# A change to a kernel

A Trainium2 kernel in raw Bass. Each change is traced through the code before it is run; then its result is given, and at the end why.

## The inputs

From the reference program:

~~~python
D_MODEL = 1024
BATCH = 1
SEQ = 256
DEPTH = 1
N_META = 16
RMS_EPS = 1e-6
N_HEADS = 16
HEAD_DIM = 64
ATTN_WIDTH = N_HEADS * HEAD_DIM
ROT_DIM = HEAD_DIM // 4
ROPE_THETA = 500000.0
IDX_HEADS = 8
IDX_DIM = 64
IDX_ROT_DIM = IDX_DIM // 4
TOPK_KEYS_MAX = 256
Q_BLOCK = 128
SSM_INNER = 2 * D_MODEL
SSM_HEAD_DIM = 64
SSM_HEADS = SSM_INNER // SSM_HEAD_DIM
SSM_GROUPS = 4
SSM_STATE = 128
CONV_WIDTH = 4
CONV_CH = SSM_INNER + 2 * SSM_GROUPS * SSM_STATE
CHUNK = 128
N_EXPERTS = 32
TOP_K = 4
EXPERT_FF = D_MODEL
SWIGLU_LIMIT = 7.0
SWIGLU_ALPHA = 1.702
N_BRANCH = 2
IN_SPLITS = (ATTN_WIDTH, ATTN_WIDTH, ATTN_WIDTH, IDX_HEADS * IDX_DIM, IDX_DIM, IDX_HEADS, SSM_INNER, SSM_INNER, SSM_GROUPS * SSM_STATE, SSM_GROUPS * SSM_STATE, SSM_HEADS, N_BRANCH * D_MODEL)
IN_WIDTH = sum(IN_SPLITS)
kernel_name = "hybrid_dsa_ssd_moe_block"
_drawn_inputs = setup_inputs
def setup_inputs(seed: int = 0) -> dict:
    key = jax.random.key(seed)
    ks = jax.random.split(key, 21)
    def nrm(k, shape, scale):
        return jax.random.normal(k, shape, jnp.float32) * scale
    dt0 = jnp.exp(jax.random.uniform(ks[6], (DEPTH, SSM_HEADS), jnp.float32) * (math.log(0.1) - math.log(0.001)) + math.log(0.001))
    return {
        'x': nrm(ks[0], (BATCH, SEQ, D_MODEL), 1.0),
        'meta_tokens': nrm(ks[1], (N_META, D_MODEL), 1.0),
        'norm1_g': 1.0 + nrm(ks[2], (DEPTH, D_MODEL), 0.05),
        'w_in': nrm(ks[3], (DEPTH, D_MODEL, IN_WIDTH), D_MODEL ** -0.5),
        'conv_w': nrm(ks[4], (DEPTH, CONV_WIDTH, CONV_CH), CONV_WIDTH ** -0.5),
        'conv_b': nrm(ks[5], (DEPTH, CONV_CH), 0.02),
        'dt_bias': dt0 + jnp.log(-jnp.expm1(-dt0)),
        'a_log': jnp.log(jax.random.uniform(ks[7], (DEPTH, SSM_HEADS), jnp.float32, 1.0, 16.0)),
        'd_skip': 1.0 + nrm(ks[8], (DEPTH, SSM_HEADS), 0.1),
        'ssm_norm_g': 1.0 + nrm(ks[9], (DEPTH, SSM_INNER), 0.05),
        'w_o_attn': nrm(ks[10], (DEPTH, ATTN_WIDTH, D_MODEL), ATTN_WIDTH ** -0.5),
        'w_o_ssm': nrm(ks[11], (DEPTH, SSM_INNER, D_MODEL), SSM_INNER ** -0.5),
        'w_out': nrm(ks[12], (DEPTH, D_MODEL, D_MODEL), D_MODEL ** -0.5),
        'norm2_g': 1.0 + nrm(ks[13], (DEPTH, D_MODEL), 0.05),
        'w_router': nrm(ks[14], (DEPTH, D_MODEL, N_EXPERTS), D_MODEL ** -0.5),
        'b_router': nrm(ks[15], (DEPTH, N_EXPERTS), 0.01),
        'w_gate_up': nrm(ks[16], (DEPTH, N_EXPERTS, D_MODEL, 2 * EXPERT_FF), D_MODEL ** -0.5),
        'b_gate_up': nrm(ks[17], (DEPTH, N_EXPERTS, 2 * EXPERT_FF), 0.02),
        'w_down': nrm(ks[18], (DEPTH, N_EXPERTS, EXPERT_FF, D_MODEL), EXPERT_FF ** -0.5),
        'b_down': nrm(ks[19], (DEPTH, N_EXPERTS, D_MODEL), 0.02),
        'final_g': 1.0 + nrm(ks[20], (D_MODEL,), 0.05),
    }
def setup_inputs(seed=0):
    import zlib
    import numpy as np
    out = dict(_drawn_inputs(seed))
    spreads = {}
    factors = {'b_gate_up': 5.693, 'b_down': 6.619}
    for name, (base, spread) in spreads.items():
        noise = np.random.default_rng([zlib.crc32(name.encode()), seed]).standard_normal(out[name].shape)
        drawn = base * np.exp(spread * noise) if base else spread * noise
        out[name] = jnp.asarray(drawn.astype(out[name].dtype))
    for name, factor in factors.items():
        out[name] = (out[name] * factor).astype(out[name].dtype)
    return out
~~~

## The kernel

This version passes the check below. Parts that the changes do not touch are left out, as marked.

~~~python
import math
import numpy as np
import concourse.bass as bass
from concourse import mybir
F32 = mybir.dt.float32
BF16 = mybir.dt.bfloat16
I32 = mybir.dt.int32
U32 = mybir.dt.uint32
ALU = mybir.AluOpType
ACT = mybir.ActivationFunctionType
AX = mybir.AxisListType
P = 128
D = 1024
SEQ = 256
N_META = 16
T_ALL = N_META + SEQ
RT = SEQ // P
KD = D // P
HEADS, HD = 16, 64
IDX_HEADS = 8
ROT = HD // 4
HALF = ROT // 2
ROPE_THETA = 500000.0
TOPK_KEYS = 64
SSM_INNER = 2 * D
SSM_HEADS = 32
GROUPS = 4
GH = SSM_HEADS // GROUPS
CONV_W = 4
CONV_TILES = (SSM_INNER + 2 * GROUPS * P) // P
EXPERTS = 32
TOP_K = 4
FF = D
LIMIT = 7.0
ALPHA = 1.702
EPS = 1e-6
SLOTS = 64
OVERFLOW_MAX = SEQ * TOP_K // SLOTS
# ... lines 39 to 44 stand in the diff
C_KI, C_Z, C_X, C_DT, C_GATE = 3584, 3656, 5704, 8776, 8808
BLOCKS = (["S"] + [f"X{i}" for i in range(6)] + [f"Z{i}" for i in range(4)] + ["QI", "K0", "K1", "V0", "V1", "Q0", "Q1"]
          + ["G2", "G3"] + [f"OS{i}" for i in range(4)] + ["G0", "G1", "OA0", "OA1", "WO0", "WO1"])
GATE_ORDER = (2, 3, 0, 1)
PAIRS = HEADS // 2
NB = {name: n for n, name in enumerate(BLOCKS)}
RING = 5
NORM_ORDER = (0, RT, 1)
K_ORDER = (1, 0) + tuple(range(2, KD))
SLOT = KD * 512
S_COLS = KD * 104
GU_PARTS = 2
DN_PARTS = 1
def constants():
    part = np.arange(P)[:, None]
    free = np.arange(P)[None, :]
    inv = np.exp(np.float32(-math.log(ROPE_THETA)) * np.arange(HALF, dtype=np.float32) / np.float32(HALF)).astype(np.float32)
    ang = np.arange(T_ALL, dtype=np.float32)[:, None] * inv[None, :]
    table = np.concatenate([np.cos(ang), np.sin(ang)], axis=1).astype(np.float32)
    rope = np.zeros((P, 3, ROT), np.float32)
    rope[:, 0] = table[N_META:N_META + P]
    rope[:, 1] = table[N_META + P:]
    rope[:N_META, 2] = table[:N_META]
    block = np.arange(1, 4)[:, None]
    parts = {
        "ident": (part == free),
        "tri_le": (part <= free),
        "tri_lt": (part < free),
        "ones": np.ones((P, P)),
        "slots": np.tile((SLOTS * np.arange(4)[:, None] + free % SLOTS).reshape(1, -1), (P, 1)),
        "causal": (free <= part),
        "causal_neg": np.where(free <= part, 0.0, MASKED),
        "experts": np.tile(np.arange(EXPERTS), (P, 1)),
        "row_expert": part % EXPERTS,
        "rope": rope.reshape(P, -1),
        "codes": np.tile((EXPERTS * block + np.arange(EXPERTS)[None, :]).reshape(1, -1), (P, 1)),
        "thresholds": np.tile((SLOTS * block + 0 * np.arange(EXPERTS)[None, :]).reshape(1, -1), (P, 1)),
        "turns": np.tile(np.arange(OVERFLOW_MAX), (P, 1)),
    }
    at, where = 0, {}
    for name, a in parts.items():
        where[name] = (at, at + a.shape[1])
        at += a.shape[1]
    return np.concatenate([a.astype(np.float32) for a in parts.values()], axis=1), where
def build(nc, x, meta_tokens, norm1_g, w_small, w_blocks, conv_w, conv_b, dt_bias, a_log, d_skip, ssm_norm_g,
          norm2_g, w_router, b_router, w_gate_up, b_gate_up, w_down, b_down, final_g, out):
    table, where = constants()
    const_dram = nc.inline_tensor(table, name="const_table")
    def mem(name, cols, dt=F32):
        return nc.alloc_sbuf_tensor(name, [P, cols], dt)
# ... lines 95 to 100 left out
    weights = mem("weights", (RING + 1) * SLOT)
    last_slot = weights[:, RING * SLOT:]
# ... lines 103 to 107 left out
    stat = mem("stat", 64)
# ... lines 109 to 223 left out
    for e, parts in HELD.items():
        for kind, i in parts:
            held[e, kind, i] = [free_gu.pop(0)] if kind == "gu" else [arena[:, 6144:7168], late[:, 3072:4096]]
    held_gu = [key for key in held if key[1] == "gu"]
    held_dn = [key for key in held if key[1] == "dn"]
# ... lines 229 to 231 left out
    def wslot(name):
        n = NB[name] % RING
        return split(weights[:, n * SLOT:n * SLOT + (S_COLS if name == "S" else SLOT)], KD)
    gu_chunk = [split(weights[:, 0:4 * SLOT], KD)[:, k, :] for k in range(KD)]
    dn_chunk = [weights[:, 4 * SLOT + D * k:4 * SLOT + D * (k + 1)] for k in range(4)] \
        + [last_slot[:, D * k:D * (k + 1)] for k in range(4)]
    def sem(name):
        return nc.alloc_semaphore(name)
    const_in, rows_in, vec_in, late_in = sem("const_in"), sem("rows_in"), sem("vec_in"), sem("late_in")
    x_in = [sem(f"x_in{t}") for t in range(RT + 1)]
    slot_in = [sem(f"slot_in{i}") for i in range(RING)]
    cols_ps, cols_ok = sem("cols_ps"), sem("cols_ok")
    sq1, rstd1, xn_ok, xnT_ps, hnT_ok = sem("sq1"), sem("rstd1"), sem("xn_ok"), sem("xnT_ps"), sem("hnT_ok")
    small_ps, small_ok = sem("small_ps"), sem("small_ok")
    zeroed = sem("zeroed")
    dt_dve, dt_act, acs_ps = sem("dt_dve"), sem("dt_act"), sem("acs_ps")
    conv_ps, conv_ok, xbc_ok = sem("conv_ps"), sem("conv_ok"), sem("xbc_ok")
    dve_chain, act_chain, pool_chain = sem("dve_chain"), sem("act_chain"), sem("pool_chain")
    xrow_ps, xrow_ok, bcb_ps, brow_ok, cbm_ok = sem("xrow_ps"), sem("xrow_ok"), sem("bcb_ps"), sem("brow_ok"), sem("cbm_ok")
    abc_ps, arg_ok, exp_ok, decay_ok = sem("abc_ps"), sem("arg_ok"), sem("exp_ok"), sem("decay_ok")
    pool_x = sem("pool_x")
    z_ps, tanh_ok, z_used = sem("z_ps"), sem("tanh_ok"), sem("z_used")
    state_ps, state_ok = sem("state_ps"), sem("state_ok")
    yd_ps, yo_ps, y_read = sem("yd_ps"), sem("yo_ps"), sem("y_read")
    y_ok, ysq_ok, yn_ok, yT_ps, ssmT_ok = sem("y_ok"), sem("ysq_ok"), sem("yn_ok"), sem("yT_ps"), sem("ssmT_ok")
    proj_ps, proj_ok = sem("proj_ps"), sem("proj_ok")
    kmeta_ps, kmeta_ok = sem("kmeta_ps"), sem("kmeta_ok")
    rope_ok = sem("rope_ok")
    turn_ps, turn_ok = sem("turn_ps"), sem("turn_ok")
    idx_ps, relu_ok, relu_used, score_ok = sem("idx_ps"), sem("relu_ok"), sem("relu_used"), sem("score_ok")
    mask_ok = sem("mask_ok")
    gate_ps, gate_ok = sem("gate_ps"), sem("gate_ok")
    s_ps, s_ok, exp_s_ok, prob_ok, pT_ps, pT_ok, pv_ps = (sem(n) for n in (
        "s_ps", "s_ok", "exp_s_ok", "prob_ok", "pT_ps", "pT_ok", "pv_ps"))
    attnT_ok = sem("attnT_ok")
    os_ps, os_ok, oa_ps, u_ok, uT_ps, uT_act, uT_dve, wo_ps, h2_ok = (sem(n) for n in (
        "os_ps", "os_ok", "oa_ps", "u_ok", "uT_ps", "uT_act", "uT_dve", "wo_ps", "h2_ok"))
    sq2, rstd2, hn2_ok, hn2T_ps = sem("sq2"), sem("rstd2"), sem("hn2_ok"), sem("hn2T_ps")
    logit_ps, negv_ok, e4_ok, dense_ok, route_ps, route_ok = (sem(n) for n in (
        "logit_ps", "negv_ok", "e4_ok", "dense_ok", "route_ps", "route_ok"))
    dwT_ok = sem("dwT_ok")
    bias_in, bias_part, gu_free, dn_free = sem("bias_in"), sem("bias_free"), sem("gu_free"), sem("dn_free")
    gu_in = [sem(f"gu_in{i}") for i in range(GU_PARTS)]
    held_in = {key: sem("held_in_%d_%s%d" % key) for key in held}
    dn_in = [sem(f"dn_in{i}") for i in range(DN_PARTS)]
    h2T_dve, h2T_act, wr_ok, count_ok = sem("h2T_dve"), sem("h2T_act"), sem("wr_ok"), sem("count_ok")
    hot_ok, bias_ps, xrow_ps2, xrow_sb, selw_ok = (sem(n) for n in ("hot_ok", "bias_ps", "xrow_ps2", "xrow_sb", "selw_ok"))
    sel_ok, selT_ps, selT_ok, xe_ps, xe_ok, gu_ps, gmin_ok, upc_ok, upg_ok, sig_ok, act_ok = (sem(n) for n in (
        "sel_ok", "selT_ps", "selT_ok", "xe_ps", "xe_ok", "gu_ps", "gmin_ok", "upc_ok", "upg_ok", "sig_ok", "act_ok"))
    actT_ps, actT_ok, ysb_ok, scat_ps, scat_top_ps = sem("actT_ps"), sem("actT_ok"), sem("ysb_ok"), sem("scat_ps"), sem("scat_top_ps")
    codes_ok, sq3, root3, rstd3, out_ok, out_in = sem("codes_ok"), sem("sq3"), sem("root3"), sem("rstd3"), sem("out_ok"), sem("out_in")
    def loaded(eng, name):
        n = NB[name]
        eng.wait_ge(slot_in[n % RING], 16 * (n // RING + 1))
    def used_up(name):
        i = int(name[-1]) if name[-1].isdigit() else 0
        return {"S": (small_ps, 1), "X": (conv_ps, 4 * i + 4), "Z": (z_ps, 2 * i + 2), "K": (kmeta_ps, 1), "V": (kmeta_ps, 1),
                "Q": (proj_ps, 2 if name == "QI" else 12 + 2 * i), "G": (gate_ps, 2 * (GATE_ORDER.index(i) if name[0] == "G" else 0) + 2), "OS": (os_ps, 2 * i + 2),
                "OA": (oa_ps, 3 + i), "WO": (wo_ps, i + 3)}[name if name == "S" else name[:-1]]
    def real(t):
        return slice(N_META + P * t, N_META + P * t + P)
    block = nc.Block()
    with block:
        @block.sync
        def _(sp):
            for t in NORM_ORDER:
                if t < RT:
                    sp.dma_start(hrow[:, t, :], x[0, P * t:P * t + P, :]).then_inc(x_in[t], 16)
                else:
                    sp.dma_start(hmeta[0:N_META, :], meta_tokens).then_inc(x_in[t], 16)
            sp.dma_start(rows1[96:120, :], conv_b[0].rearrange("(j p) -> j p", p=P)).then_inc(rows_in, 16)
            sp.dma_start(rows1[120:128, :], norm1_g[0].rearrange("(j p) -> j p", p=P)).then_inc(rows_in, 16)
            sp.dma_start(rows2[0:16, :], ssm_norm_g[0].rearrange("(j p) -> j p", p=P)).then_inc(rows_in, 16)
            sp.dma_start(rows2[16:24, :], norm2_g[0].rearrange("(j p) -> j p", p=P)).then_inc(rows_in, 16)
            for i, v in enumerate((dt_bias, a_log, d_skip)):
                sp.dma_start(bc[:, i, :], v[0].partition_broadcast(P)).then_inc(vec_in, 16)
            def load_held(keys):
                for e, kind, i in keys:
                    if kind == "gu":
                        at = FF * 2 * (i % 4)
                        sp.dma_start(held[e, kind, i][0], w_gate_up[e, i // 4, :, at:at + 2 * FF]).then_inc(held_in[e, kind, i], 16)
                    else:
                        for part, kk in zip(held[e, kind, i], (2 * i, 2 * i + 1)):
                            sp.dma_start(part, w_down[e, 0, :, D * kk:D * kk + D]).then_inc(held_in[e, kind, i], 16)
            def load_down(e, i, cols=slice(0, 2 * SLOT)):
                dst = weights[:, 4 * SLOT + cols.start:4 * SLOT + cols.stop]
                sp.dma_start(dst, w_down[bass.ds(e, 1), i, :, cols].rearrange("e p n -> (e p) n")).then_inc(dn_in[i], 16)
            def load_gate_up(e, i, cols=slice(0, 2 * SLOT)):
                dst = weights[:, 2 * SLOT * i + cols.start:2 * SLOT * i + cols.stop]
                sp.dma_start(dst, w_gate_up[bass.ds(e, 1), i, :, cols].rearrange("e p n -> (e p) n")).then_inc(gu_in[i], 16)
            lower, upper = slice(0, SLOT), slice(SLOT, 2 * SLOT)
            for n, name in enumerate(BLOCKS):
                if name == "X0":
                    sp.wait_ge(rows_in, 80)
                if name == "WO0":
                    sp.wait_ge(pv_ps, PAIRS)
                    sp.dma_start(w_r, w_router[0].rearrange("(k p) n -> p k n", p=P)).then_inc(late_in, 16)
                    sp.dma_start(br_bc, b_router[0].partition_broadcast(P)).then_inc(late_in, 16)
                    sp.dma_start(bdn[0:EXPERTS, :], b_down[0]).then_inc(late_in, 16)
                    sp.dma_start(gf_bc, final_g.partition_broadcast(P)).then_inc(late_in, 16)
                    load_down(0, 0, upper)
                    load_held(held_gu[0:3])
                if n >= RING:
                    sp.wait_ge(*used_up(BLOCKS[n - RING]))
                if name == "X4":
                    sp.wait_ge(hnT_ok, KD)
                    sp.dma_start(bias_raw, b_gate_up[0]).then_inc(bias_in, 16)
                if name == "S":
                    sp.dma_start(weights[:, 0:S_COLS], w_small).then_inc(slot_in[0], 16)
                else:
                    at = n % RING * SLOT
                    sp.dma_start(weights[:, at:at + SLOT], w_blocks[n - 1]).then_inc(slot_in[n % RING], 16)
            def load_expert(u, e, peeled=False):
                def kept_out(v, kind, kk):
                    return peeled and (("gu", kk) if kind == "gu" else ("dn", kk // 2)) in HELD.get(v, [])
                def wanted(v, kind, i, per):
                    return [kk for kk in range(per * i, per * i + per) if not kept_out(v, kind, kk)]
                for kind, parts, load, freed, counts in (("gu", GU_PARTS, load_gate_up, gu_free, KD), ("dn", DN_PARTS, load_down, dn_free, 4)):
                    per = KD // parts
                    for i in range(parts):
                        need = wanted(u, kind, i, per)
                        if not need:
                            continue
# ... lines 355 to 363 stand in the diff
            load_held(held_dn)
            sp.wait_ge(*used_up("OA0"))
            load_gate_up(0, 0, upper)
            sp.wait_ge(*used_up("OA1"))
            load_gate_up(0, 1, lower)
            sp.wait_ge(uT_ps, RT)
            load_held(held_gu[3:4])
            sp.wait_ge(*used_up("WO0"))
            load_gate_up(0, 1, upper)
            sp.wait_ge(*used_up("WO1"))
            load_down(0, 0, lower)
            sp.wait_ge(logit_ps, 2)
            load_held(held_gu[4:5])
            sp.wait_ge(hn2_ok, RT)
            sp.wait_ge(scat_ps, 1)
            load_held(held_gu[5:])
            with sp.Fori(1, LOOPED) as u:
                load_expert(u, u)
            for u in range(LOOPED, EXPERTS):
                load_expert(u, u, peeled=True)
            sp.wait_ge(route_ok, 1)
            over = sp.value_load(n_over[0:1, 0:1], min_val=0, max_val=OVERFLOW_MAX)
            with sp.If(over > 0):
                sp.wait_ge(codes_ok, 1)
                with sp.Fori(0, over) as j:
                    jj = nc.s_assert_within(j, 0, OVERFLOW_MAX - 1)
                    code = sp.value_load(codes[0:1, bass.ds(jj, 1)], min_val=0, max_val=4 * EXPERTS - 1)
                    load_expert(jj + EXPERTS, code % EXPERTS)
            for t in range(RT):
                sp.wait_ge(out_ok, t + 1)
                sp.dma_start(out[0, P * t:P * t + P, :], final[:, t, :]).then_inc(out_in, 16)
            sp.wait_ge(out_in, 16 * RT)
        @block.gpsimd
        def _(pool):
            def per_head(v):
                return v.unsqueeze(2).broadcast_to([v.shape[0], GH, HD])
            pool.wait_ge(bias_in, 16)
            for i in range(3):
                pool.tensor_copy(bias_part16, bias_raw).then_inc(bias_part, 1)
# ... lines 403 to 408 left out
            for g in range(GROUPS):
                hs = slice(GH * g, GH * g + GH)
# ... lines 411 to 428 left out
        def _(pe):
            def turn(dst, src):
                return pe.transpose(dst, src, ident[0:src.shape[0], 0:src.shape[0]])
# ... lines 432 to 436 left out
            for i, t in enumerate(NORM_ORDER):
                pe.wait_ge(xn_ok, i + 1)
                for k in K_ORDER:
                    mm = turn(bank(k)[:, real(t) if t < RT else slice(0, N_META)], xn[0:P if t < RT else N_META, t, P * k:P * k + P])
                    if i == len(NORM_ORDER) - 1:
                        mm.then_inc(xnT_ps, 1)
            def small_proj():
                loaded(pe, "S")
                for t in range(3):
                    rows = real(t) if t < 2 else slice(0, N_META)
# ... lines 447 to 451 left out
            for j in range(CONV_TILES):
# ... lines 453 to 457 left out
                for i, k in enumerate(K_ORDER):
# ... lines 459 to 564 left out
            def turned(parts):
# ... lines 566 to 570 left out
                for dst, src in parts:
                    mm = turn(bank(turn_banks[m])[:, dst], src)
                mm.then_inc(turn_ps, 1)
            def at(i):
                return slice(P * i, P * i + P)
# ... lines 576 to 582 left out
            def turn_keys(ks):
                for k in ks:
                    turned([(slice(0, N_META), kraw[0:N_META, 2, P * k:P * k + P]), (real(0), kraw[:, 0, P * k:P * k + P]),
# ... lines 586 to 609 left out
            for k in range(KD):
                for i, name in enumerate(("K0", "K1", "V0", "V1")):
# ... lines 612 to 668 left out
            def turn_probs(p):
# ... lines 670 to 673 left out
                for o in range(2):
# ... lines 675 to 678 left out
                    for i, c in enumerate((16, 160, 288)):
                        mm = turn(bank(2 + o)[:, at(i)], pr[:, c:c + P])
                    mm.then_inc(pT_ps, 1)
            def values(p):
                pe.wait_ge(pT_ok, 2 * p + 2)
                heads_of = [(o, slice(HD * (2 * p + o), HD * (2 * p + o) + HD)) for o in range(2)]
# ... lines 685 to 761 left out
            pe.wait_ge(dense_ok, 1)
            pe.matmul(bank(6)[:, 0:32], tri_lt, routed[:, 0, :], start=True, stop=True)
            pe.matmul(bank(6)[:, 32:64], ones, routed[:, 0, :], start=True, stop=False)
            pe.matmul(bank(6)[:, 32:64], tri_lt, routed[:, 1, :], start=False, stop=True).then_inc(route_ps, 1)
            for t in range(RT):
                mm = pe.matmul(bank(4)[:, 0:32], ones, routed[:, t, :], start=(t == 0), stop=(t == 1))
            for t in range(RT):
                mm = turn(bank(7)[0:EXPERTS, P * t:P * t + P], dense_w[:, t, :])
            mm.then_inc(route_ps, 1)
            open_sums(1).then_inc(scat_ps, 1)
            def down_bias(quarters):
                for n in quarters:
                    t, c = n // 2, n % 2
                    pe.matmul(bank(n), dwT[0:EXPERTS, t, :], bdn[0:EXPERTS, 512 * c:512 * c + 512],
                              start=False, stop=False, skip_group_check=True)
            quarters = [(b, a) for b in range(2) for a in range(2)]
            def gather(u):
                pe.wait_ge(hn2_ok, 2)
                pe.wait_ge(sel_ok, u + 1)
                for t in range(RT):
                    for c in range(2):
                        mm = pe.matmul(bank(6)[64 * c:64 * c + 64, :], sel[:, t, :], hn2[:, t, 512 * c:512 * c + 512],
                                       start=(t == 0), stop=(t == RT - 1))
                mm.then_inc(xrow_ps2, 1)
            def turn_tokens(u):
                pe.wait_ge(xrow_sb, u + 1)
                for j in range(4):
                    mm = turn(bank(5)[:, P * j:P * j + P], xrow[:, P * j:P * j + P])
                mm.then_inc(xe_ps, 1)
            def start_bias(u):
                pe.wait_ge(xe_ok, u + 1)
                pe.wait_ge(hot_ok, u + 1)
                for b, a in quarters:
                    mm = pe.matmul(bank(4 + b)[64 * a:64 * a + 64, :], one_expert[0:96, :],
                                   bias_parts[0:96, FF * b + 512 * a:FF * b + 512 * a + 512], start=True, stop=False)
                mm.then_inc(bias_ps, 1)
            def part_of(u, kind, i, peeled):
                if isinstance(u, int) and (u, kind, i) in held:
                    parts = held[u, kind, i]
                    pe.wait_ge(held_in[u, kind, i], 16 * len(parts))
# ... lines 802 to 808 stand in the diff
                    w = part_of(u, "gu", k, peeled)
                    w = w[0] if w else gu_chunk[k]
                    for b, a in quarters:
                        mm = pe.matmul(bank(4 + b)[64 * a:64 * a + 64, :], xe[:, 2 * (k % 4) + k // 4, :],
                                       w[:, FF * b + 512 * a:FF * b + 512 * a + 512], start=False, stop=(k == KD - 1))
                    mm.then_inc(gu_free, 1)
            def turn_selection(u):
                pe.wait_ge(selw_ok, u + 1)
                for t in range(RT):
                    mm = turn(bank(7)[:, P * t:P * t + P], selw[:, t, :])
                mm.then_inc(selT_ps, 1)
            def turn_act(u):
                pe.wait_ge(act_ok, u + 1)
                for j in range(4):
                    mm = turn(bank(4)[:, P * j:P * j + P], act[:, P * j:P * j + P])
                mm.then_inc(actT_ps, 1)
            def down(u, peeled):
                pe.wait_ge(actT_ok, u + 1)
                pe.wait_ge(selT_ok, u + 1)
                for kk in range(KD):
                    a, j = kk // 4, kk % 4
                    if kk % 2 == 0:
                        pair = part_of(u, "dn", kk // 2, peeled) or dn_chunk[kk:kk + 2]
                    for c in range(2):
                        mm = pe.matmul(bank(7)[64 * c:64 * c + 64, :], actT[:, P * j + SLOTS * a:P * j + SLOTS * a + SLOTS],
# ... lines 834 to 841 stand in the diff
                                       start=False, stop=False, skip_group_check=True)
                    mm.then_inc(scat_ps if t else scat_top_ps, 1)
            def prepare(u):
# ... lines 845 to 852 stand in the diff
                elif isinstance(u, int):
                    down_bias(range(3))
                turn_act(u)
                if ahead:
                    turn_tokens(u + 1)
                elif isinstance(u, int):
                    down_bias(range(3, 4))
# ... lines 860 to 879 stand in the diff
            def link(ins):
                chain[0] += 1
                ins.then_inc(act_chain, 1)
                act_e.wait_ge(act_chain, chain[0])
            def act_f(o, i, f, **kw):
                return nc.scalar.activation(o, i, f, **kw)
            def copy(o, i):
                return nc.scalar.activation(o, i, ACT.Copy)
            act_e.dma_start(const[:, :], const_dram[:, :]).then_inc(const_in, 16)
            act_e.dma_start(rows1[0:96, :], conv_w[0].rearrange("w (j p) -> (w j) p", p=P)).then_inc(rows_in, 16)
            act_e.wait_ge(zeroed, 2)
            act_f(stat[:, 9:10], stat[:, 8:9], ACT.Sqrt)
            for i, t in enumerate(NORM_ORDER):
                n = P if t < RT else N_META
                src = hrow[:, t, :] if t < RT else hmeta[0:n, :]
                act_e.wait_ge(x_in[t], 16)
                act_f(xn[0:n, t, :], src, ACT.Square, accum_out=stat[0:n, t:t + 1]).then_inc(sq1, 1)
                act_e.wait_ge(sq1, i + 1)
                act_f(stat[0:n, 3 + t:4 + t], stat[0:n, t:t + 1], ACT.Sqrt, scale=1.0 / D, bias=stat[0:n, 8:9]).then_inc(rstd1, 1)
            act_e.wait_ge(small_ps, 1)
            copy(small[:, 0:2, :].rearrange("p t c -> p (t c)"), bank(0)[:, 0:208])
            copy(small[0:N_META, 2, :], bank(0)[0:N_META, 208:312]).then_inc(small_ok, 1)
            act_e.wait_ge(dt_dve, 1)
            link(act_f(dt_e, dt_n, ACT.Exp))
            act_e.wait_ge(vec_in, 48)
            act_f(ea_log, bc[:, 1, :], ACT.Exp)
            act_f(dt_l, dt_e, ACT.Ln, bias=ones[:, 0:1]).then_inc(dt_act, 1)
            for j in range(CONV_TILES):
                act_e.wait_ge(conv_ok, j + 1)
                act_f(xbcT[:, j, :], conv_acc[:, j % 3, :], ACT.Silu, bias=convb_col[j]).then_inc(xbc_ok, 1)
                if j == 11:
                    act_e.wait_ge(acs_ps, 1)
                    copy(acs.rearrange("p a b -> p (a b)"), bank(0)[:, 0:192]).then_inc(dt_act, 1)
            act_e.wait_ge(dt_dve, 4)
            act_e.wait_ge(dt_act, 2)
            act_f(eacs, acs[:, 0:2, :], ACT.Exp)
            act_f(cdec, acs[:, 3, :], ACT.Exp)
            act_f(wdec, wdec, ACT.Exp).then_inc(dt_act, 1)
            def y_square(g, t):
                act_e.wait_ge(y_ok, 2 * g + t + 1)
                link(act_f(square_junk, yrow[:, t, :], ACT.Square, accum_out=ss_y[:, 2 * (g % 4) + t:2 * (g % 4) + t + 1]))
                act_e.wait_ge(act_chain, chain[0])
                act_f(ss_y[:, 8 + 2 * g + t:9 + 2 * g + t], ss_y[:, 2 * g + t:2 * g + t + 1], ACT.Sqrt,
                      scale=1.0 / 512, bias=stat[:, 8:9]).then_inc(ysq_ok, 1)
            for g in range(GROUPS):
# ... lines 925 to 934 left out
                for t in range(RT):
                    for hf in range(2):
                        act_e.wait_ge(arg_ok, 4 * g + 2 * t + hf + 1)
                        act_f(argm[:, hf, :], argm[:, hf, :], ACT.Exp).then_inc(exp_ok, 1)
# ... lines 939 to 942 left out
                    act_f(tanh_z, bank(7), ACT.Tanh, scale=0.5).then_inc(tanh_ok, 1)
# ... lines 944 to 951 left out
            def turned(m, b, d, cols):
                act_e.wait_ge(turn_ps, m + 1)
                copy(d, bank(b)[:, cols]).then_inc(turn_ok, 1)
            def relu(n, banks, width):
# ... lines 956 to 958 left out
                act_f(split(relu_b[:, n % 2, 0:2 * width], 2), PS[:, banks:banks + 2, 0:width], ACT.Relu, scale=HD ** -0.5).then_inc(relu_ok, 1)
            def keys_turned(ks):
                for k in ks:
                    turned(3 + k, (6, 7, 0, 1)[k % 4], kT[:, k, :], slice(0, T_ALL))
            def queries_turned(j):
                turned(3 + KD + j, j % 2, qT[:, 2 * j:2 * j + 2, :].rearrange("p k t -> p (k t)"), slice(0, 512))
# ... lines 965 to 971 left out
            turned(1, 7, qiT[:, 1:3, :].rearrange("p k t -> p (k t)"), slice(0, 512))
            turned(2, 1, qiT[:, 3, :], slice(0, SEQ))
# ... lines 974 to 995 left out
            def gate_tanh(n):
                b, t = GATE_ORDER[n // 2], n % 2
                act_e.wait_ge(gate_ps, n + 1)
                act_f(gates[:, t, 512 * b:512 * b + 512], bank(6 + t), ACT.Tanh, scale=0.5).then_inc(gate_ok, 1)
# ... lines 1000 to 1004 left out
            def head_exp(h):
# ... lines 1006 to 1009 left out
                act_f(pr[:, 0:144], s[:, 0:144], ACT.Exp, scale=HD ** -0.5, bias=st[:, 2:3], accum_out=st[:, 4:5])
                act_f(pr[:, 144:416], s[:, 144:416], ACT.Exp, scale=HD ** -0.5, bias=st[:, 3:4], accum_out=st[:, 5:6]).then_inc(exp_s_ok, 1)
# ... lines 1012 to 1022 left out
                    head_exp(2 * p + 3)
                filled(p + 1)
                if p:
                    attn_copy(p - 1)
                for o in range(2):
                    act_e.wait_ge(pT_ps, 2 * p + o + 1)
                    if o:
                        copy(probT[0:N_META, :, 512:640], split(bank(4 + p % 2)[0:N_META, 256:512], 2))
                    copy(probT[:, o, 0:512], bank(2 + o)).then_inc(pT_ok, 1)
            attn_copy(PAIRS - 1)
            for n in range(PAIRS + 1, 2 * PAIRS):
                filled(n)
            for t in range(RT):
                act_e.wait_ge(uT_ps, t + 1)
                copy(uT[:, 0:4, P * t:P * t + P], split(bank(2 * t), 4)).then_inc(uT_act, 1)
            def square(t, c):
                act_e.wait_ge(h2_ok, 2 * t + c + 1)
                act_f(junk[2 * t + c], hrow[:, t, 512 * c:512 * c + 512], ACT.Square, accum_out=rstat[:, 2 * t + c:2 * t + c + 1]).then_inc(sq2, 1)
            def rows_turned(t):
                act_e.wait_ge(hn2T_ps, t + 1)
                copy(hn2T[:, 4:8, P * t:P * t + P], split(bank(5 + 2 * t), 4)).then_inc(h2T_act, 1)
            act_f(stat[:, 10:11], stat[:, 8:9], ACT.Sqrt)
            square(0, 0)
            square(0, 1)
            rows_turned(0)
            square(1, 0)
            square(1, 1)
            rows_turned(1)
            act_e.wait_ge(rstd2, 1)
            act_f(rstat[:, 6:8], rstat[:, 6:8], ACT.Sqrt, scale=1.0 / D, bias=stat[:, 8:9]).then_inc(rstd2, 1)
            act_f(stat[:, 11:12], stat[:, 8:9], ACT.Exp)
            act_e.wait_ge(negv_ok, 1)
            for t in range(RT):
                i = act_f(e4[:, t, 0:4], v8[:, t, 0:4], ACT.Exp, bias=rstat[:, 8 + t:9 + t], accum_out=rstat[:, 10 + t:11 + t])
            i.then_inc(e4_ok, 1)
            act_f(stat[:, 12:13], stat[:, 8:9], ACT.Sigmoid)
            act_e.wait_ge(route_ps, 2)
            copy(dwT[0:EXPERTS].rearrange("p a b -> p (a b)"), bank(7)[0:EXPERTS, 0:256]).then_inc(dwT_ok, 1)
# ... lines 1061 to 1072 stand in the diff
                copy(actT, bank(4)).then_inc(actT_ok, 1)
                act_e.wait_ge(dn_free, u * 4 + 4)
                copy(y_sb, bank(7)).then_inc(ysb_ok, 1)
            tokens_out(0)
# ... lines 1077 to 1083 stand in the diff
                with act_e.Fori(0, over) as j:
# ... lines 1085 to 1091 stand in the diff
                act_e.wait_ge(sq3, t + 1)
                act_f(rstat[:, 2 + t:3 + t], rstat[:, t:t + 1], ACT.Sqrt, scale=1.0 / D, bias=stat[:, 8:9]).then_inc(root3, 1)
        @block.vector
        def _(dve):
            V = nc.vector
            chain = [0]
            def link(ins):
                chain[0] += 1
                ins.then_inc(dve_chain, 1)
                dve.wait_ge(dve_chain, chain[0])
            V.memset(small_t[:, 208:312], 0.0).then_inc(zeroed, 1)
            V.memset(stat[:, 8:9], EPS).then_inc(zeroed, 1)
            for i, t in enumerate(NORM_ORDER):
                n = P if t < RT else N_META
                src = hrow[:, t, :] if t < RT else hmeta[0:n, :]
                dve.wait_ge(rstd1, i + 1)
                link(V.reciprocal(stat[0:n, 3 + t:4 + t], stat[0:n, 3 + t:4 + t]))
                V.tensor_scalar(xn[0:n, t, :], src, stat[0:n, 3 + t:4 + t], None, ALU.mult).then_inc(xn_ok, 1)
            dve.wait_ge(cols_ps, 1)
            V.tensor_copy(cols1[:, :], bank(0)[:, 0:P])
            V.tensor_copy(cols2[:, :], bank(0)[:, P:P + 24]).then_inc(cols_ok, 1)
            dve.wait_ge(cols_ok, 1)
            for i, k in enumerate(K_ORDER):
                dve.wait_ge(xnT_ps, i + 1)
                V.tensor_scalar(hnT[:, k, :], bank(k)[:, 0:T_ALL], g1_col[k], None, ALU.mult).then_inc(hnT_ok, 1)
            dve.wait_ge(small_ok, 1)
            dve.wait_ge(vec_in, 48)
            link(V.tensor_tensor(dt_x, small[:, :, 72:104], bc[:, 0, :].unsqueeze(1).broadcast_to([P, 3, 32]), ALU.add))
            V.scalar_tensor_tensor(out=dt_n, in0=dt_x, scalar=-1.0, in1=dt_x, op0=ALU.mult, op1=ALU.min).then_inc(dt_dve, 1)
            def conv(j):
                dve.wait_ge(conv_ps, j + 1)
                if j >= 3:
                    dve.wait_ge(xbc_ok, j - 2)
                ps, ca = bank(1 + j % 7), conv_acc[:, j % 3, :]
                link(V.tensor_scalar(ca, ps[:, 0:T_ALL], conv_col[3][j], None, ALU.mult))
                for back in range(1, CONV_W):
                    i = V.scalar_tensor_tensor(out=ca[:, back:], in0=ps[:, 0:T_ALL - back], scalar=conv_col[3 - back][j],
                                               in1=ca[:, back:], op0=ALU.mult, op1=ALU.add)
                    if back < CONV_W - 1:
# ... lines 1131 to 1165 left out
            def y_sum(g, t):
                hs = slice(GH * g, GH * g + GH)
# ... lines 1168 to 1193 left out
            for g in range(GROUPS):
                hs = slice(GH * g, GH * g + GH)
# ... lines 1196 to 1382 left out
            def slot_ids(b):
                return slots[:, 0, :] if b is None else slots[:, bass.ds(b, 1), :].rearrange("p b s -> p (b s)")
            def select(u, e, b):
                for t in range(RT):
                    j = V.tensor_scalar(sel[:, t, :], slot_ids(b)[:, 0:SLOTS], posm[:, t, bass.ds(e, 1)], None, ALU.is_equal)
                j.then_inc(sel_ok, 1)
                V.tensor_scalar(one_expert[0:96, :], cst("row_expert")[0:96, :].broadcast_to([96, SLOTS]),
                                cst("experts")[0:96, bass.ds(e, 1)], None, ALU.is_equal).then_inc(hot_ok, 1)
# ... lines 1391 to 1395 left out
            def unit(u, e, b, ahead):
                for t in range(RT):
                    j = V.tensor_scalar(selw[:, t, :], slot_ids(b), posm[:, t, bass.ds(e, 1)], dense_w[:, t, bass.ds(e, 1)],
                                        ALU.is_equal, ALU.mult)
                j.then_inc(selw_ok, 1)
                if ahead:
                    dve.wait_ge(bias_ps, u + 1)
                    select(u + 1, e + 1, b)
                dve.wait_ge(gu_free, u * KD + KD)
                V.tensor_scalar(gmin, bank(4), LIMIT, None, ALU.min).then_inc(gmin_ok, 1)
                V.tensor_scalar(upc, bank(5), LIMIT, -LIMIT, ALU.min, ALU.max).then_inc(upc_ok, 1)
                dve.wait_ge(gmin_ok, u + 1)
                dve.wait_ge(upc_ok, u + 1)
                V.scalar_tensor_tensor(out=upc, in0=upc, scalar=1.0, in1=gmin, op0=ALU.add, op1=ALU.mult).then_inc(upg_ok, 1)
                dve.wait_ge(upg_ok, u + 1)
                dve.wait_ge(sig_ok, u + 1)
                V.tensor_tensor(act, upc, sig, ALU.mult).then_inc(act_ok, 1)
                if ahead:
                    tokens_in(u + 1)
# ... lines 1415 to 1424 left out
            with dve.Fori(0, LOOPED) as u:
                unit(u, u, None, True)
            for u in range(LOOPED, EXPERTS):
                unit(u, u, None, u < EXPERTS - 1)
            over = dve.value_load(n_over[0:1, 0:1], min_val=0, max_val=OVERFLOW_MAX)
            with dve.If(over > 0):
# ... lines 1431 to 1439 left out
                with dve.Fori(0, over) as j:
                    jj = nc.s_assert_within(j, 0, OVERFLOW_MAX - 1)
                    code = dve.value_load(codes[0:1, bass.ds(jj, 1)], min_val=0, max_val=4 * EXPERTS - 1)
                    select(jj + EXPERTS, code % EXPERTS, code // EXPERTS)
                    tokens_in(jj + EXPERTS)
                    unit(jj + EXPERTS, code % EXPERTS, code // EXPERTS, False)
# ... lines 1446 to 1452 left out
_INS = ["x", "meta_tokens", "norm1_g", "w_small", "w_blocks", "conv_w", "conv_b", "dt_bias", "a_log", "d_skip", "ssm_norm_g",
        "norm2_g", "w_router", "b_router", "w_gate_up", "b_gate_up", "w_down", "b_down", "final_g"]
def laid_out(inputs):
# ... lines 1456 to 1468 left out
    gate_up = np.asarray(inputs["w_gate_up"])[0].reshape(EXPERTS, GU_PARTS, KD // GU_PARTS, P, 2 * FF)
    down = np.asarray(inputs["w_down"])[0].reshape(EXPERTS, DN_PARTS, KD // DN_PARTS, P, D)
    return {
# ... lines 1472 to 1474 left out
        "w_gate_up": gate_up.transpose(0, 1, 3, 2, 4).reshape(EXPERTS, GU_PARTS, P, 2 * SLOT),
        "w_down": down.transpose(0, 1, 3, 2, 4).reshape(EXPERTS, DN_PARTS, P, 2 * SLOT),
    }
def kernel(**inputs):
# ... lines 1479 to 1484 left out
    for name in _INS:
        a = _np.ascontiguousarray(laid[name])
        arrays[f"in_{name}_dram"] = a
        args.append(nc.dram_tensor(f"in_{name}_dram", a.shape, _mybir.dt.from_np(a.dtype), kind="ExternalInput").ap())
    args.append(nc.dram_tensor("out_dram", (1, SEQ, D), _mybir.dt.float32, kind="ExternalOutput").ap())
# ... lines 1490 to 1492 left out
~~~

## The check

Each version is built for the chip and then run in the instruction-level simulator with its race detector on. The run must end, and the outputs must be finite and agree with the reference within bounds. A version can fail by a data race, a semaphore race, a deadlock, NaN or inf, wrong values, a read of memory that it has not written, or a refusal by the build. The simulator fills memory that was never written with NaN and refuses most reads of bytes that still belong to an earlier tile. The race detector takes semaphore waits and drains, with what follows from them, as order. Queue order serves between TensorE's matmuls and transposes, except in the row-tile case below; on another engine it does not order a compute instruction's write after an earlier compute instruction's read, whatever the distance. It also counts as data races, when nothing orders them, two engines on one PSUM bank and 32-partition quadrant, reads included; two matmuls from different row tiles of one tiling mode into one bank and quadrant; and two Pool instructions in which different Q7 cores both read or both write the same 16 partitions, the cores being counted from each operand's start partition. A wait on an engine's compute instruction covers its earlier compute instructions. Most reads of SBUF or PSUM bytes last written under another tensor's name are refused, padding included.

## Change 1, to the kernel above

~~~diff
--- before.py
+++ after.py
@@ -39,6 +39,7 @@
 MASKED = -3.0e38
 PICKED = -3.3e38
 UNROUTED = 1000.0
+FINE = EXPERTS - 1
 HELD = {27: [("gu", 0), ("gu", 1)], 28: [("gu", 0)], 29: [("gu", 0)], 30: [("gu", 0), ("dn", 3)], 31: [("gu", 0)]}
 LOOPED = min(HELD)
 C_Q, C_K, C_V, C_QI = 0, 1024, 2048, 3072
@@ -355,9 +356,11 @@
                         ago = 1
                         while not set(need) & set(wanted(u - ago, kind, i, per)):
                             ago += 1
-                        sp.wait_ge(freed, (u - ago) * counts + counts // parts * (i + 1))
                         width = 2 * SLOT // per
-                        load(e, i, slice(width * (need[0] - per * i), width * (need[-1] + 1 - per * i)))
+                        halves = [need[:len(need) // 2], need[len(need) // 2:]] if peeled and u == FINE and len(need) == per else [need]
+                        for part in halves:
+                            sp.wait_ge(freed, (u - ago) * counts + counts * (part[-1] + 1) // KD)
+                            load(e, i, slice(width * (part[0] - per * i), width * (part[-1] + 1 - per * i)))
             sp.wait_ge(*used_up("G1"))
             load_gate_up(0, 0, lower)
             sp.wait_ge(os_ps, 8)
@@ -802,7 +805,9 @@
                     return parts
                 part, whole = (i // 4, {("gu", 4 * (i // 4) + j) for j in range(4)}) if kind == "gu" else (0, {("dn", j) for j in range(4)})
                 skipped = sum(whole <= set(parts) for e, parts in HELD.items() if not isinstance(u, int) or e < u) if peeled else 0
-                pe.wait_ge((gu_in if kind == "gu" else dn_in)[part], (u - skipped) * 16 + 32)
+                halves = 2 if not whole & set(HELD[FINE]) else 1
+                more = 0 if not peeled or halves == 1 else 16 if not isinstance(u, int) or u == FINE and 2 * (i % 4) >= (4 if kind == "gu" else 2) else 0
+                pe.wait_ge((gu_in if kind == "gu" else dn_in)[part], (u - skipped) * 16 + 32 + more)
                 return None
             def gate_up(u, peeled):
                 for k in range(KD):
@@ -834,8 +839,8 @@
                                        pair[kk % 2][:, 512 * c:512 * c + 512], start=(kk == 0), stop=(kk == KD - 1))
                     if kk % 2:
                         mm.then_inc(dn_free, 1)
-            def scatter(u):
-                pe.wait_ge(ysb_ok, u + 1)
+            def scatter(done):
+                pe.wait_ge(ysb_ok, done)
                 for t in range(RT):
                     for c in range(2):
                         mm = pe.matmul(bank(2 * t + c), selT[64 * c:64 * c + 64, P * t:P * t + P], y_sb[64 * c:64 * c + 64, :],
@@ -845,8 +850,10 @@
                 gather(u)
                 turn_tokens(u)
                 start_bias(u)
-            def unit(u, ahead, peeled=False):
+            def unit(u, ahead, peeled=False, owed=True):
                 gate_up(u, peeled)
+                if owed:
+                    scatter(u)
                 turn_selection(u)
                 if ahead:
                     gather(u + 1)
@@ -860,20 +867,22 @@
                 down(u, peeled)
                 if ahead:
                     start_bias(u + 1)
-                scatter(u)
             pe.wait_ge(bias_part, 6)
             pe.wait_ge(count_ok, 1)
             pe.wait_ge(dwT_ok, 1)
             prepare(0)
-            with pe.Fori(0, LOOPED) as u:
+            unit(0, True, owed=False)
+            with pe.Fori(1, LOOPED) as u:
                 unit(u, True)
             for u in range(LOOPED, EXPERTS):
                 unit(u, u < EXPERTS - 1, peeled=True)
+            scatter(EXPERTS)
             over = pe.value_load(n_over[0:1, 0:1], min_val=0, max_val=OVERFLOW_MAX)
             with pe.If(over > 0):
                 with pe.Fori(0, over) as j:
                     prepare(j + EXPERTS)
-                    unit(j + EXPERTS, False, peeled=True)
+                    unit(j + EXPERTS, False, peeled=True, owed=False)
+                    scatter(j + EXPERTS + 1)
         @block.scalar
         def _(act_e):
             chain = [0]
@@ -1061,12 +1070,14 @@
             def tokens_out(u):
                 act_e.wait_ge(xrow_ps2, u + 1)
                 copy(xrow, bank(6)).then_inc(xrow_sb, 1)
-            def unit(u, ahead):
+            def unit(u, ahead, last=False):
                 act_e.wait_ge(selT_ps, u + 1)
                 act_e.wait_ge(scat_ps, u + 1)
                 copy(selT, bank(7)[:, 0:256]).then_inc(selT_ok, 1)
                 act_e.wait_ge(gmin_ok, u + 1)
                 act_f(sig, gmin, ACT.Sigmoid, scale=ALPHA).then_inc(sig_ok, 1)
+                if last:
+                    act_f(stat[:, 13:14], stat[:, 8:9], ACT.Sqrt)
                 if ahead:
                     tokens_out(u + 1)
                 act_e.wait_ge(actT_ps, u + 1)
@@ -1077,7 +1088,7 @@
             with act_e.Fori(0, LOOPED) as u:
                 unit(u, True)
             for u in range(LOOPED, EXPERTS):
-                unit(u, u < EXPERTS - 1)
+                unit(u, u < EXPERTS - 1, last=u == EXPERTS - 1)
             act_e.wait_ge(route_ok, 1)
             over = act_e.value_load(n_over[0:1, 0:1], min_val=0, max_val=OVERFLOW_MAX)
             with act_e.If(over > 0):
@@ -1085,7 +1096,6 @@
                     tokens_out(j + EXPERTS)
                     unit(j + EXPERTS, False)
                     act_e.wait_ge(scat_ps, j + EXPERTS + 2)
-            act_f(stat[:, 13:14], stat[:, 8:9], ACT.Sqrt)
             for t in range(RT):
                 act_e.wait_ge(*((scat_ps, EXPERTS + 1) if t else (scat_top_ps, EXPERTS)))
                 act_f(junk2[t], PS[:, 2 * t:2 * t + 2, :], ACT.Square, accum_out=rstat[:, t:t + 1]).then_inc(sq3, 1)
~~~

### Trace

1. Hunks in order.
   - `FINE = 31`.
   - SP `load_expert`: the `freed` wait now follows the last slice of each piece. For peeled expert 31, a whole part is loaded as two DMAs on the same `gu_in[i]` or `dn_in[i]`.
   - PE `part_of`: adds `more` (0 or 16) to the wait.
   - `scatter(done)` waits `ysb_ok >= done`.
   - PE `unit` gains `owed`, with `scatter(u)` after `gate_up`. The tail scatter leaves the unit.
   - PE driver: unit 0 is peeled, the loop starts at 1, `scatter(EXPERTS)` comes after, and overflow scatters itself.
   - ACT: the Sqrt into `stat[:, 13:14]` moves into the last unit.

2. Do the new `freed` values release slices too early? For gate/up, `counts` is 8. A full part 0 gives 8*4//8 = 4 and part 1 gives 8, as before. Expert 27, part 0, needs [2,3] and gives 4. For down, `counts` is 4 and a full part gives 4. Expert 30 keeps out pair 3 and needs 0..5, giving 4*6//8 = 3, so the wait is 29*4+3 = 119. At 119 the PE has read pairs 0, 1 and 2 of expert 29. The DMA writes columns 0..6143 only, while pair 3 reads slices 6 and 7. These are disjoint.

3. Expert 31 pieces. Gate/up part 0 needs [1,2,3], length 3, so it stays one DMA. Part 1 needs [4,5,6,7] and splits into [4,5] (wait `gu_free` 30*8+6 = 246, columns 0..4095) and [6,7] (wait 248, columns 4096..8191). Down splits into [0..3] (wait `dn_free` 30*4+2 = 122, columns 0..4095) and [4..7] (wait 124, columns 4096..8191). Expert 30 took pair 3 from held memory but still increments `dn_free` for it. So 124 also covers expert 29's reads of slices 6 and 7. The memory side is closed.

4. Do the totals match the PE waits? `gu_in[1]` gets 32 for expert 0 and 16 for each of 1..30, making 512. Expert 31 then adds 16 and 16: 528, 544. The PE waits 31*16+32 = 528 at k=4 and 5, and 544 at k=6 and 7. `dn_in[0]` has the same totals. Pair 0 waits 528. Pair 1 has 2*1 >= 2, so it waits 544, which is only stricter. Pairs 2 and 3 wait 544. `gu_in[0]` has `halves` 1 and no extra. Overflow unit 32 on split parts waits 32*16+32+16 = 560, matching 544+16. `skipped` is 0, since no HELD entry holds a whole part. There is no missing count and no hang.

5. Can the wait for 528 be met by the wrong DMA? On `gu_in[1]` SP runs, for the two halves,
   `sp.wait_ge(freed, ...)`
   `load(e, i, slice(...))`
   twice. The second DMA's only gate is `gu_free >= 248`, meaning PE finished k=7 of expert 30. Nothing in it waits for the first DMA to complete. PE may reach 248 right after 246, two k-steps later, so both transfers can be in flight. From 512, the k=4 wait for 528 needs 16 increments. The two DMAs together supply 32, each climbing toward 16 as its engines finish. Eight from [4,5] and eight from [6,7] reach 528 while part of [4,5] is still in flight.

6. Does one issuing queue order them? The Trainium skill's DMA page says completion is not FIFO per issuing engine. It also says that two in-flight DMAs sharing one semaphore let an earlier threshold pass before the first has landed. The strongly ordered increment orders writes only within one SDMA engine. Fast engines can contribute both of their increments while a slow engine has contributed neither. The suspicion stays open on `gu_in[1]`.

7. Does the down load share it? Pair 0 of expert 31 waits `dn_in[0] >= 528`. The first half is issued after 122 and the second after 124. Both gates are met by expert 30's `down`, well before expert 31's `down`. Again two DMAs can be in flight under an intermediate threshold. The strict wait at pair 1 does not protect pair 0.

8. Do older loads show the same pattern? Expert 0's two halves are awaited only at 32, their sum. The two DMAs of a held down pair are awaited at 16*len(parts) = 32. `vec_in` is awaited at 48 for three and `rows_in` at 80 for five. A `slot_in` slot is reloaded only after `used_up` shows that PE passed the earlier wait. Expert u+1's load on `gu_in` follows a `gu_free` value produced after PE passed expert u's wait. In the printed lines, only the new 528 thresholds divide two concurrent DMAs.

9. Deferred scatter: unit 0 skips it. Unit 1 waits `ysb_ok >= 1` and scatters expert 0. Unit 15 waits 15. Unit 31 waits 31, and the final scatter waits 32. ACT's `scat_ps >= u+1` before copying `selT` is met by `open_sums` plus scatters 0..u-1, all before `turn_selection(u)`. Thus `selT` is not overwritten before its reader ends. `y_sb` for u is written after `actT_ps` u+1, later than that scatter. Bank 7 is rewritten by `turn_selection(u)` after `ysb_ok >= u`, so ACT's read of it is over. Overflow scatters wait j+33, which its own unit supplies. No cycle appears.

10. Banks 0 to 3: `down_bias` accumulates with `start=False` after scatter 30, and scatter 31 follows later. Addition order changes nothing material. `unit(0, True)` has an integer u, but `ahead` is true, so the `elif` bias branches stay untaken.

11. ACT Sqrt reads the EPS column, written early and awaited through `zeroed`, and writes `stat[:, 13:14]`, which no printed line reads. Only copies follow in unit 31. It closes.

12. Ranking: the scatter move and slice arithmetic hold. The split loads leave semaphore increments from two unordered DMAs able to meet one wait at 528, on `gu_in[1]` first and `dn_in[0]` next. A data hazard on the weights follows from that same wait, but the semaphore condition is met first. The forecast is a semaphore race.

Verdict before the run: it fails with a semaphore race (chance of passing: 23 in 100).

### Result

The version failed with a semaphore race.

~~~text
SemaphoreRace: PE (I-2426) waits for semaphore $201 gu_in1 >= 528, which can be met by SP (I-213) (incremented it to 528) and also by SP (I-215) (incremented it to 544): on hardware the wait may pass after either.
~~~

## Trying a fix

Step 5 found it: I-213 is likely the [4,5] load and I-215 the [6,7] load, both counting on `gu_in1`, so increments of either can meet 528. Step 7 shows the same on `dn_in[0]`. Each second half needs its own semaphore.

~~~diff
--- before.py
+++ after.py
@@ -276,4 +276,5 @@
     held_in = {key: sem("held_in_%d_%s%d" % key) for key in held}
     dn_in = [sem(f"dn_in{i}") for i in range(DN_PARTS)]
+    fine_in = {kind: sem(f"fine_in_{kind}") for kind in ("gu", "dn")}
     h2T_dve, h2T_act, wr_ok, count_ok = sem("h2T_dve"), sem("h2T_act"), sem("wr_ok"), sem("count_ok")
     hot_ok, bias_ps, xrow_ps2, xrow_sb, selw_ok = (sem(n) for n in ("hot_ok", "bias_ps", "xrow_ps2", "xrow_sb", "selw_ok"))
@@ -315,10 +316,10 @@
                         for part, kk in zip(held[e, kind, i], (2 * i, 2 * i + 1)):
                             sp.dma_start(part, w_down[e, 0, :, D * kk:D * kk + D]).then_inc(held_in[e, kind, i], 16)
-            def load_down(e, i, cols=slice(0, 2 * SLOT)):
+            def load_down(e, i, cols=slice(0, 2 * SLOT), into=None):
                 dst = weights[:, 4 * SLOT + cols.start:4 * SLOT + cols.stop]
-                sp.dma_start(dst, w_down[bass.ds(e, 1), i, :, cols].rearrange("e p n -> (e p) n")).then_inc(dn_in[i], 16)
-            def load_gate_up(e, i, cols=slice(0, 2 * SLOT)):
+                sp.dma_start(dst, w_down[bass.ds(e, 1), i, :, cols].rearrange("e p n -> (e p) n")).then_inc(dn_in[i] if into is None else into, 16)
+            def load_gate_up(e, i, cols=slice(0, 2 * SLOT), into=None):
                 dst = weights[:, 2 * SLOT * i + cols.start:2 * SLOT * i + cols.stop]
-                sp.dma_start(dst, w_gate_up[bass.ds(e, 1), i, :, cols].rearrange("e p n -> (e p) n")).then_inc(gu_in[i], 16)
+                sp.dma_start(dst, w_gate_up[bass.ds(e, 1), i, :, cols].rearrange("e p n -> (e p) n")).then_inc(gu_in[i] if into is None else into, 16)
             lower, upper = slice(0, SLOT), slice(SLOT, 2 * SLOT)
             for n, name in enumerate(BLOCKS):
@@ -359,7 +360,7 @@
                         width = 2 * SLOT // per
                         halves = [need[:len(need) // 2], need[len(need) // 2:]] if peeled and u == FINE and len(need) == per else [need]
-                        for part in halves:
+                        for n, part in enumerate(halves):
                             sp.wait_ge(freed, (u - ago) * counts + counts * (part[-1] + 1) // KD)
-                            load(e, i, slice(width * (part[0] - per * i), width * (part[-1] + 1 - per * i)))
+                            load(e, i, slice(width * (part[0] - per * i), width * (part[-1] + 1 - per * i)), fine_in[kind] if n else None)
             sp.wait_ge(*used_up("G1"))
             load_gate_up(0, 0, lower)
@@ -806,7 +807,7 @@
                 part, whole = (i // 4, {("gu", 4 * (i // 4) + j) for j in range(4)}) if kind == "gu" else (0, {("dn", j) for j in range(4)})
                 skipped = sum(whole <= set(parts) for e, parts in HELD.items() if not isinstance(u, int) or e < u) if peeled else 0
-                halves = 2 if not whole & set(HELD[FINE]) else 1
-                more = 0 if not peeled or halves == 1 else 16 if not isinstance(u, int) or u == FINE and 2 * (i % 4) >= (4 if kind == "gu" else 2) else 0
-                pe.wait_ge((gu_in if kind == "gu" else dn_in)[part], (u - skipped) * 16 + 32 + more)
+                pe.wait_ge((gu_in if kind == "gu" else dn_in)[part], (u - skipped) * 16 + 32)
+                if peeled and isinstance(u, int) and u == FINE and not whole & set(HELD[FINE]) and i % 4 >= 2:
+                    pe.wait_ge(fine_in[kind], 16)
                 return None
             def gate_up(u, peeled):
~~~

`gu_in[1]` and `dn_in[0]` again get one load for expert 31, total 528, and overflow unit 32 waits 544. Gate/up slices 6 and 7 and down pairs 2 and 3 also wait 16 on their own semaphore. Two more semaphores are needed; about 241 to 242 looks within 256. The deferred scatter, reordered against `down_bias` and `turn_selection`, could still hide a second fault, but its counts agree. Chance of passing: 86 in 100.

The patched version passed the check.

The run confirms the separate semaphores. It does not show whether the overflow branch ran, and a chip did not run it. The patch cures the fault and keeps the split, the deferred scatter and the early Sqrt, at the cost of two semaphores. Down pair 1 now needs only the first half. The forecast's "reordered against `down_bias` and `turn_selection`" is false: `scatter(u)` moves only past `gate_up(u + 1)`, and still precedes that unit's `turn_selection` and `down_bias`.

## Why change 1 failed

The deciding rule is on the Trainium skill's page "DMA: Bandwidth & Descriptors": completion is not FIFO per issuing engine, and with two DMAs in flight on one semaphore, a wait can pass before the first has landed. Before the change, expert 31 had one DMA per part, and that DMA waited for a count that PE gave after its wait for expert 30 on the same semaphore. A chip could multiply with stale weights; this was not run.

The trace in hindsight. The forecast of the trace was right. Steps 5 and 6 decided it, and they hold. The message confirms the semaphore and both totals. Step 7's second instance, on `dn_in[0]`, follows from the code but is not in the message; the patched version removes it through `fine_in["dn"]`. The deferred scatter (step 9) and the early Sqrt (step 11) stay unchanged in the patched version, which passed, so this check finds no fault in either.

To carry over. When two DMAs count on one semaphore, as when one load is split, look for any wait on an intermediate total while both can be in flight. A correct final total does not show which transfer has landed when a wait on an intermediate total passes.
